# A change to a kernel

A Trainium2 kernel in raw Bass. Each change is traced through the code before it is run; then its result is given, and at the end why.

## The inputs

From the reference program:

~~~python
D_MODEL = 1024
BATCH = 1
SEQ = 512
DEPTH = 2
DEC_BATCH = 8
DEC_SEQ = 1
PAST_LEN = 1024
PAGE_SIZE = 128
N_EVEN = (DEPTH + 1) // 2
N_ODD = DEPTH // 2
D_CONV = D_MODEL // 2
CONV_W = 3
N_HEADS_B = 8
HEAD_DIM_B = (D_MODEL // 2) // N_HEADS_B
D_ATT = N_HEADS_B * HEAD_DIM_B
DILATED_PAIRS = ((128, 1), (512, 4), (2048, 16))
WINDOW_MAX = max(w for w, _ in DILATED_PAIRS)
ATT_BLOCK = 128
NEG_INF = -1e30
POOL_WINDOWS = (2, 4, 8, 16)
POOL_GROUP = D_MODEL // len(POOL_WINDOWS)
POOL_STATE = max(POOL_WINDOWS) - 1
PEER_HEADS = 8
PEER_QDIM = 256
PEER_HALF = PEER_QDIM // 2
N_KEYS = 128
N_EXPERTS = N_KEYS * N_KEYS
PEER_TOPK = 16
PEER_CHUNK = 256
NORM_EPS = 1e-6
kernel_name = 'hybrid_conv_dilated_pool_peer_step'
_drawn_inputs = setup_inputs
def setup_inputs(seed: int = 0) -> dict:
    key = jax.random.key(seed)
    ks = jax.random.split(key, 20)
    f32 = jnp.float32
    wb = min(WINDOW_MAX, PAST_LEN)
    def nrm(k, shape, scale):
        return jax.random.normal(k, shape, f32) * scale
    return {
        'x_prompt': nrm(ks[0], (BATCH, SEQ, D_MODEL), 1.0),
        'x_sample': nrm(ks[1], (DEC_BATCH, DEC_SEQ, D_MODEL), 1.0),
        'state_conv': nrm(ks[2], (N_EVEN, DEC_BATCH, CONV_W - 1, D_CONV), 1.0),
        'state_win_k': nrm(ks[3], (N_EVEN, DEC_BATCH, wb, N_HEADS_B, HEAD_DIM_B), 1.0),
        'state_win_v': nrm(ks[4], (N_EVEN, DEC_BATCH, wb, N_HEADS_B, HEAD_DIM_B), 1.0),
        'state_pool': nrm(ks[5], (N_ODD, DEC_BATCH, POOL_STATE, D_MODEL), 1.0),
        'norm_mix': 1.0 + nrm(ks[6], (DEPTH, D_MODEL), 0.1),
        'w_in_ab': nrm(ks[7], (N_EVEN, D_MODEL, 3 * D_CONV + 3 * D_ATT), D_MODEL ** -0.5),
        'conv_w': nrm(ks[8], (N_EVEN, CONV_W, D_CONV), 0.5),
        'w_out_ab': nrm(ks[9], (N_EVEN, D_CONV + D_ATT, D_MODEL), (D_CONV + D_ATT) ** -0.5),
        'pool_w': nrm(ks[10], (N_ODD, len(POOL_WINDOWS), POOL_GROUP, POOL_GROUP), POOL_GROUP ** -0.5),
        'pool_b': nrm(ks[11], (N_ODD, len(POOL_WINDOWS), POOL_GROUP), 0.01),
        'pool_scale': 1.0 + nrm(ks[12], (N_ODD, D_MODEL), 0.1),
        'norm_ffn': 1.0 + nrm(ks[13], (DEPTH, D_MODEL), 0.1),
        'peer_wq': nrm(ks[14], (DEPTH, D_MODEL, PEER_HEADS * PEER_QDIM), D_MODEL ** -0.5),
        'peer_subkeys': nrm(ks[15], (DEPTH, PEER_HEADS, 2, N_KEYS, PEER_HALF), PEER_HALF ** -0.5),
        'peer_u': nrm(ks[16], (DEPTH, N_EXPERTS, D_MODEL), D_MODEL ** -0.5),
        'peer_v': nrm(ks[17], (DEPTH, N_EXPERTS, D_MODEL), 0.2),
        'norm_final': 1.0 + nrm(ks[18], (D_MODEL,), 0.1),
    }
def setup_inputs(seed=0):
    import zlib
    import numpy as np
    out = dict(_drawn_inputs(seed))
    spreads = {}
    factors = {'pool_b': 6.141}
    for name, (base, spread) in spreads.items():
        noise = np.random.default_rng([zlib.crc32(name.encode()), seed]).standard_normal(out[name].shape)
        drawn = base * np.exp(spread * noise) if base else spread * noise
        out[name] = __import__('jax').numpy.asarray(drawn.astype(out[name].dtype))
    for name, factor in factors.items():
        out[name] = (out[name] * factor).astype(out[name].dtype)
    return out
~~~

## The kernel

This version passes the check below. Parts that the changes do not touch are left out, as marked.

~~~python
import concourse.bass as bass
from concourse import mybir
from concourse.alu_op_type import AluOpType as ALU
from contextlib import ExitStack
import math
f32 = mybir.dt.float32
u32 = mybir.dt.uint32
i32 = mybir.dt.int32
ACT = mybir.ActivationFunctionType
AX = mybir.AxisListType
P = 128
D = 1024
KD = D // P
SEQ = 512
T = SEQ // P
B = 8
L = 2
NH = 8
HD = 64
DA = NH * HD
CA = DA // P
PAST = 1024
PH = 8
HC = 2 * PH
NK = 128
NE = NK * NK
TOP = 16
# ... lines 28 to 35 stand in the diff
PS = max(POOL_W) - 1
WC = P
NW = 2
NW_FIRST = 4
BT = T // 2
BN = BT * P
HT_N = BN + B
NB = 5
ACC_BANKS = (6, 4)
SLOTS = 8
ROW = 2 * D
DVE_LAG = 3
ADD_AT = 3
LEAD = 6
RUN = 3
RUNS = 3
COPIED = 112 * RUN * RUNS
DIAGS = 4
SETS = 4
PAIRS = TOP // 2
LOW = PH * B
OLDER, OLDEST = 96, 32
NKV = 4
NS = 2 * P + 1
TASKS = T * PH + 1
NORMS = ((1, 2, 0), (1, 2, 0), (3, 4), (3, 4), (1, 2), (1, 2), (3, 4, 0), (3, 4, 0), (1,), (2,), (3,), (4,), (0,))
FINAL = 8
GAINS = range(2, FINAL)
GROW = 32
def has_sample(l, b):
    return (l, b) in ((0, 0), (1, 1))
REPEATED = ((1, 0), (1, 1))
OUTPUTS_AT = {9: (0,), 10: (1, 2), 11: (3, 4), 12: (5,), 13: (6,), 14: (7,)}
def whole_pieces(l, b):
    out = []
    e = 4 * l + 2 * b
# ... lines 72 to 80 stand in the diff
                out.append((("hT", e, j, half), 1))
        if has_sample(l, b):
            out.append((("hT", e, "s", 0), 1))
# ... lines 84 to 93 stand in the diff
            out.append((("kn", b, j), 1))
        out.append((("own",), 1))
        for j in range(BT):
            out.append((("vn", b, j), 1))
        out.append((("vs",), 1))
        for kind in ("attend", -1), ("exp", 0), ("count", 0):
            out.append(((kind[0], b, kind[1]), 1))
        gated = [("p", b, kind, c) for kind in "cxb" for c in range(CA)]
        for m in range(BT * NH + 1):
            out.append((("attend", b, m), 0.9))
            out.append((("exp", b, m + 1), 0.9))
            if m == 8:
                out.append((("scored_sample",), 1))
                out.append((("tails", b), 1))
            if m < 12:
                out.append((gated[m], 2.8))
            out.append((("count", b, m + 1), 0.9))
            if m < 8:
                out.append((("qrep", m), 1))
            elif m == 8:
                out.append((("weighed",), 0))
            else:
                if m == 9:
                    out.append((("weights",), 1))
                for n in OUTPUTS_AT.get(m, ()):
# ... lines 119 to 128 left out
    elif l == 0:
        transposed(e)
        for kind in "qk":
# ... lines 132 to 137 left out
        for kind in ("attend", -1), ("exp", 0), ("count", 0):
# ... lines 139 to 149 left out
        for half in range(2):
# ... lines 151 to 154 left out
    else:
# ... lines 156 to 163 left out
        if b == 1:
            out.extend([(("pl", b, BT, 0), 2), (("pl", b, BT, 1), 2)])
# ... lines 166 to 173 left out
    for hc in range(0, together, 2):
        out.extend([(("q", l, b, hc + 1), 2.8), (("sc", l, b, hc), 0.2), (("sc", l, b, hc + 1), 0.2),
# ... lines 176 to 186 left out
    for piece, n in whole_pieces(l, b):
        if piece[0] in ("p", "wo", "q"):
# ... lines 189 to 193 left out
def opening():
    todo = pieces(0, 0)
    n = [piece for piece, _ in todo].index(("sc", 0, 0, EARLY - 1)) + 1
    return [piece for piece, _ in todo[:n]], todo[n:]
AHEAD = TOP // 2
HALF = TOP // 2
def searched_at(task):
    return (task - 1) * TOP - AHEAD
def agenda():
    found = {}
    def spread(todo, start, end):
        scale = (end - start) / sum(n for _, n in todo)
        at = float(start)
        for piece, n in todo:
            found.setdefault(math.floor(at), []).append(piece)
            at += n * scale
    spread(opening()[1], -LEAD, 2.5 * TOP)
    for l, b, start, queries, end in ((0, 1, 2.5 * TOP, 12.8 * TOP, 19.8 * TOP), (1, 0, 20 * TOP, 28 * TOP, 33.8 * TOP),
                                      (1, 1, 34 * TOP, 44 * TOP, 51 * TOP)):
        todo = pieces(l, b)
        n = [piece for piece, _ in todo].index(("q", l, b, 0))
        spread(todo[:n], start, queries)
        spread(todo[n:], queries, end)
    for at, todo in found.items():
        for piece in todo:
            if piece[0] == "sc":
                l, b, hc = piece[1:]
                assert at + DVE_LAG < searched_at(l * TASKS + b * BT * PH + hc // 2), piece
    return found
AGENDA = agenda()
def closing():
# ... lines 225 to 234 stand in the diff
    return tau % TASKS == T * PH
def steps(tau):
    return PAIRS if is_sample(tau) else TOP
def first(tau):
    return tau * TOP - tau // TASKS * (TOP - PAIRS)
def places(tau, k):
    n = TOP // steps(tau)
    return range(k * n, (k + 1) * n)
def jobs_of(piece):
    kind = piece[0]
    if kind in ("hT", "p", "v", "kn", "vn", "vs", "wo", "wt", "skT", "pp", "pps", "pl", "q", "sc"):
        return [piece]
    if kind == "small":
        return [("conv_state",), ("conv_w",)]
    if kind == "own":
        return [("kns",), ("qns",)]
    if kind == "tails":
        return [("us",)] if piece[1] == 0 else [("utail",)]
    if kind == "attend":
        b, m = piece[1:]
        out = []
# ... lines 256 to 264 left out
    if kind in ("rep", "gain"):
# ... lines 266 to 271 left out
def all_pieces():
    return [piece for l in range(L) for b in range(2) for piece, _ in pieces(l, b)]
def chunk_list():
    return [piece for piece in all_pieces() if piece[0] in ("p", "v", "wo", "q")]
def pair_homes():
    chunks = chunk_list()
    cut = chunks.index(("q", 0, 0, 0)) // 2
    last, homes, after = {}, [], {}
    for n in range(len(chunks) // 2):
        usable = range(NW_FIRST if n < cut else NW)
        home = min(usable, key=lambda b: last.get(b, b - NW_FIRST))
# ... lines 283 to 285 left out
        homes.append((home, sum(h == home for h, _ in homes)))
# ... lines 287 to 297 left out
def build(nc, x_prompt, x_sample, state_conv, state_win_k, state_win_v, state_pool, norm_mix, w_in_ab,
# ... lines 299 to 303 left out
    with ctx:
        def sb(name, shape, dt=f32):
            return ctx.enter_context(nc.sbuf_tensor(name, shape, dt))
        def sem(name):
            return ctx.enter_context(nc.semaphore(name))
        X = sb("X", [P, T + 1, D])
        H = sb("H", [P, (T + 1) * D])
        Hv = H[:, :].rearrange("p (s d) -> p s d", d=D)
# ... lines 312 to 316 left out
        VN = sb("VN", [P, T, DA])
        YT = sb("YT", [P, KD, HT_N])
        SKT = sb("SKT", [P, HC, NK])
        G = sb("G", [P, D])
        ident = sb("ident", [P, P])
        COUNT = sb("COUNT", [P, T, P])
        MASKED = sb("MASKED", [P, T, P])
        POOL_CUR = sb("POOL_CUR", [P, NG, P])
        POOL_PREV = sb("POOL_PREV", [P, NG, P])
        POOL_FIRST = sb("POOL_FIRST", [P, NG, P])
        POOL_STATE_M = sb("POOL_STATE_M", [P, NG, B])
        POOL_NEW_M = sb("POOL_NEW_M", [P, NG, B])
        repeat = MASKED[0:B, 0, :]
        ones_row = X[GROW:GROW + 1, 0, 0:P]
        diag = sb("diag", [P, DIAGS, P])
        sel_b = sb("sel_b", [P, B])
        pidx = sb("pidx", [P, PAIRS], u32)
        pex = sb("pex", [P, PAIRS])
        ones = sb("ones", [P, 1])
        convw = sb("convw", [P, 3, CA])
        u_last = sb("u_last", [P, CA, 2])
# ... lines 338 to 344 stand in the diff
        snegm, sden, srden = (sb(name, [P, 1]) for name in ("snegm", "sden", "srden"))
        iota16 = sb("iota16", [P, TOP])
        W = sb("W", [P, 4 * 2 * NK])
        scw = W[:, 2 * NK:4 * NK].rearrange("p (c k) -> p c k", c=2)
        cand = W[:, 4 * NK:6 * NK]
        candw = W[:, 6 * NK:8 * NK]
        onehot = sb("onehot", [P, 2, TOP, TOP])
        sv = sb("sv", [P, 2, TOP])
        si = sb("si", [P, 2, TOP], u32)
        sif = sb("sif", [P, 2, TOP])
        ci = sb("ci", [P, TOP], u32)
        cij = sb("cij", [P, 2, TOP], u32)
        cijf = sb("cijf", [P, 2, TOP])
        picked = sb("picked", [P, 2, TOP])
        cs = sb("cs", [P, SETS, TOP])
        ncs = sb("ncs", [P, SETS])
        idx = sb("idx", [P, SETS, TOP], u32)
        ex = sb("ex", [P, SETS, TOP])
        exsum = sb("exsum", [P, SETS])
        rsum = sb("rsum", [P, 2])
        dots = sb("dots", [P, SETS, TOP])
# ... lines 366 to 368 left out
        hrep = (H[:, BT * D + D:BT * D + 2 * D], KT[:, :, :].rearrange("p c n -> p (c n)")[:, 0:D])
# ... lines 370 to 384 left out
        vT = X[:, 3:5, :].rearrange("p s d -> p (s d)")[:, 0:CA * HT_N].rearrange("p (c n) -> p c n", c=CA)
# ... lines 386 to 409 left out
        UW = BN + 2
# ... lines 411 to 416 left out
        S = H[:, 3 * D:4 * D].rearrange("p (a n) -> p a n", a=2)
        PT = H[:, 4 * D:5 * D].rearrange("p (a n) -> p a n", a=2)
# ... lines 419 to 422 left out
        pT = [SC[:, b * BT * HC * NK:b * BT * HC * NK + BT * D].rearrange("p (t c n) -> p t c n", t=BT, c=KD)
              for b in range(2)]
        prev_rows = YTf[:, 2 * HT_N + 4 * NK:2 * HT_N + 4 * NK + D]
# ... lines 426 to 430 left out
        pstate = HTf[:, 0:D]
        SCt = SC[:, 0:T * HC * NK].rearrange("p (t h k) -> p t h k", t=T, h=HC)
        sc64 = SC[:, T * HC * NK:T * HC * NK + 2 * NK]
        dist = COUNT[:, :, :].bitcast(i32)
# ... lines 435 to 444 left out
        HOMES, AFTER = pair_homes()
        PSUM = ctx.enter_context(nc.psum_tensor("PSUM", [P, 8, 512], f32))
        bank_full = [sem(f"bank_full{b}") for b in range(NB)]
        bank_emptied = [sem(f"bank_emptied{b}") for b in range(NB)]
        x_loaded = sem("x_loaded")
        x2_loaded = sem("x2_loaded")
        g_loaded = sem("g_loaded")
        small_loaded = sem("small_loaded")
        sk_loaded = sem("sk_loaded")
        w_loaded = [sem(f"w_loaded{n}") for n in range(NW_FIRST)]
        kv_loaded = [sem(f"kv_loaded{n}") for n in range(NKV)]
        pool_loaded = sem("pool_loaded")
        sample_moved = [sem(f"sample_moved{n}") for n in range(2)]
        repeat_ready = sem("repeat_ready")
        own_stored = sem("own_stored")
        tail_stored = sem("tail_stored")
        state_loaded = sem("state_loaded")
        stored = sem("stored")
        pool_stored = sem("pool_stored")
        kstage_stored = [sem(f"kstage_stored{n}") for n in range(2)]
        cache_copied = [sem(f"cache_copied{n}") for n in range(2)]
# ... lines 466 to 471 stand in the diff
        own_weighed = sem("own_weighed")
        max_ready = sem("max_ready")
        exp_ready = sem("exp_ready")
        probs_ready = sem("probs_ready")
        y_done = sem("y_done")
        y_normed = sem("y_normed")
        k_scored = sem("k_scored")
        so_done = sem("so_done")
        sy_masked = sem("sy_masked")
        sy_done = sem("sy_done")
        sy_moved = sem("sy_moved")
        sprobs_ready = sem("sprobs_ready")
        smax_ready = sem("smax_ready")
        sexp_ready = sem("sexp_ready")
        landed = [sem(f"landed{s}") for s in range(SLOTS)]
        ring_cleared = sem("ring_cleared")
        prev_saved = sem("prev_saved")
        dot_done = sem("dot_done")
        v_freed = sem("v_freed")
        idx_ready = sem("idx_ready")
        cs_ready = sem("cs_ready")
# ... lines 493 to 504 left out
        def wait_emptied(eng, name):
            b, use = JOBS[name]
            eng.wait_ge(bank_emptied[b], use + 1)
        def task(l, i, h):
# ... lines 509 to 515 left out
        def rows_by(e, n=None):
            return sum(len(slots) for slots in NORMS[:e]) + (len(NORMS[e]) if n is None else n)
# ... lines 518 to 526 left out
        def _(sp):
# ... lines 528 to 531 left out
            def load_pair(n):
# ... lines 533 to 535 left out
                elif piece[0] == "v":
                    src = w_in_ab[0, (5 * CA + piece[2]) // 2]
                elif piece[0] == "wo":
# ... lines 539 to 543 left out
            def load_norm(e):
                if e:
                    sp.wait_ge(rows_normed, rows_by(e - 1))
                src = norm_final.unsqueeze(0) if e == FINAL else (norm_ffn if e % 2 else norm_mix)[e // 4:e // 4 + 1, :]
                if e in GAINS:
                    sp.dma_start(G[GROW:GROW + 1, :], src).then_inc(g_loaded, 16)
                else:
                    sp.dma_start(G[:], src.to_broadcast([P, D])).then_inc(g_loaded, 16)
# ... lines 552 to 562 left out
            def front(piece):
# ... lines 564 to 567 left out
                if kind == "normed" and piece[2] == len(NORMS[piece[1]]) - 1:
# ... lines 569 to 595 left out
                if kind == "so" and piece[1] in (4, 5):
                    t = BT + piece[1] - 4
                    wait_full(sp, ("vs",))
                    sp.dma_start(X[:, t + 1, :], x_prompt[0, t * P:(t + 1) * P, :]).then_inc(x2_loaded, 16)
# ... lines 600 to 614 left out
                if piece == ("squares", 4, 0):
# ... lines 616 to 620 left out
                    sp.dma_start(pscale, pool_scale[0:1, :].to_broadcast([P, D])).then_inc(pool_loaded, 16)
                    sp.dma_start(pbias, pool_b.rearrange("o g n -> o (g n)").to_broadcast([P, D])).then_inc(pool_loaded, 16)
                if piece == ("squares", 6, 0):
                    wait_full(sp, ("q", 1, 0, HC - 1))
                    sp.dma_start(pstate[0:B * PS, :], state_pool[0].rearrange("b j n -> (b j) n")).then_inc(state_loaded, 16)
                if piece == ("normed", 6, len(NORMS[6]) - 1):
                    sp.dma_start(pool_prompt[0, 0, :, :], Hv[P - PS:P, T, :]).then_inc(pool_stored, 16)
                    sp.dma_start(pool_sample[0, :, PS - 1, :], Hv[0:B, 0, :]).then_inc(pool_stored, 16)
            for t in range(BT):
                sp.dma_start(X[:, t + 1, :], x_prompt[0, t * P:(t + 1) * P, :]).then_inc(x_loaded, 16)
            sp.wait_ge(consts, 1)
            sp.dma_start(X[0:B, 0, :], x_sample.rearrange("b s d -> (b s) d")).then_inc(x_loaded, 16)
# ... lines 633 to 637 left out
            for piece in all_pieces():
                front(piece)
            for t in range(T):
                sp.wait_ge(rows_normed, rows_by(FINAL + t))
                store(y_prompt[0, t * P:(t + 1) * P, :], Hv[:, t + 1, :])
            sp.wait_ge(rows_normed, rows_by(FINAL + T))
            store(y_sample.rearrange("b s d -> (b s) d"), Hv[0:B, 0, :])
# ... lines 645 to 652 left out
        def _(pool):
            made = [0]
            def step(ins):
                made[0] += 1
                ins.then_inc(pool_consts, 1)
                pool.wait_ge(pool_consts, made[0])
# ... lines 659 to 710 left out
        def _(pe):
# ... lines 712 to 819 left out
            def pooled(b, j, half):
                t = b * BT + j
                out = open_bank(("pp", b, j, half))
                before = prev_rows if (b, j) == (1, 0) else Hv[:, t, :]
                for c in range(4):
# ... lines 825 to 828 left out
                    last = nc.tensor.matmul(o_, Hv[:, t + 1, cols], (POOL_CUR if t else POOL_FIRST)[:, g, :],
# ... lines 830 to 835 left out
            def pooled_sample():
                pe.wait_ge(state_loaded, 16)
                out = open_bank(("pps",))
                for ch in range(KD):
# ... lines 840 to 843 left out
                    last = nc.tensor.matmul(o_, Hv[0:B, 0, ch * P:(ch + 1) * P], POOL_NEW_M[0:B, g, :],
# ... lines 845 to 860 left out
            def repeat_gain(e):
                pe.wait_ge(g_loaded, 16 * (e + 1))
                for half in range(2):
                    out = open_bank(("gain", e, half))
                    close_bank(nc.tensor.matmul(out[:, :], ones_row, G[GROW:GROW + 1, half * 512:(half + 1) * 512],
                                                start=True, stop=True), ("gain", e, half))
            def repeat_rows(l):
                if l == 0:
                    pe.wait_ge(repeat_ready, 1)
                    pe.wait_ge(dot_done, first(task(0, BT + 1, 0)))
                for half in range(2):
                    out = open_bank(("rep", l, half))
                    close_bank(nc.tensor.matmul(out[:, :], repeat, Hv[0:B, 0, half * 512:(half + 1) * 512],
                                                start=True, stop=True), ("rep", l, half))
            def front(piece):
# ... lines 876 to 878 left out
                if kind == "hT":
                    e, j, half = piece[1:]
                    if j == "s":
                        pe.wait_ge(rows_normed, rows_by(e))
                        transposes(piece, B, chunks(Hv[0:B, 0, :], KD))
                    else:
                        pe.wait_ge(rows_normed, rows_by(e, j + 1))
                        slot = NORMS[e][j]
                        transposes(piece, P, chunks(Hv[:, slot, half * 512:(half + 1) * 512]))
                if kind == "small":
# ... lines 889 to 972 left out
                if kind == "gain":
# ... lines 974 to 995 left out
            def accumulate(n, tau, k, out_n, opens, closes):
                use = first(tau) + k
                pe.wait_ge(diag_ready, use + 1)
                for half in range(2):
                    last = nc.tensor.matmul(PSUM[0:out_n, accumulator(n) + half, :], diag[:, use % DIAGS, 0:out_n],
                                            rows[:, use % SLOTS, D + half * 512:D + half * 512 + 512],
# ... lines 1002 to 1004 left out
            def wait_accumulator(n):
# ... lines 1006 to 1008 left out
                elif n:
                    pe.wait_ge(acc_added, min(n, max(n - 1, 1)))
            def front_at(tau, k):
                for place in places(tau, k):
                    for piece in AGENDA.get(tau * TOP + place, ()):
                        front(piece)
            pe.wait_ge(pool_consts, 2)
            for piece in opening()[0]:
                front(piece)
            for at in range(-LEAD, 0):
                for piece in AGENDA.get(at, ()):
                    front(piece)
            for l in range(L):
                for i in range(T):
                    n = unit(l, i)
                    wait_accumulator(n)
                    for h in range(PH):
                        for k in range(TOP):
                            accumulate(n, task(l, i, h), k, P, h == 0, h == PH - 1)
                            front_at(task(l, i, h), k)
# ... lines 1029 to 1035 left out
        def _(act):
            def copy_out(name, out, src, scale=1.0):
                wait_full(act, name)
                emptied(nc.scalar.activation(out, src, ACT.Copy, scale=scale), name)
            def wide(name, n=4, width=P):
                return bank(name)[:, 0:n * width].rearrange("p (c n) -> p c n", c=n)
            def two_tiles(piece, n=P):
                return bank(piece)[:, 0:BT * n].rearrange("p (t n) -> p t n", t=BT)
            def attend(b, m):
                n = BT * NH
                if m >= 1:
                    w = (b * BT + (m - 1) // NH + 1) * P
                    if m >= 3:
                        act.wait_ge(y_done, b * n + m - 2)
                    copy_out(("pT", b, m - 1), PT[:, (m - 1) % 2, 0:w], bank(("pT", b, m - 1))[:, 0:w])
                if (m >= 2 and (m - 2) % NH == NH - 1) or m == n:
                    j = (m - 2) // NH
                    copy_out(("yT", b, j), YT[:, CA:2 * CA, j * P:(j + 1) * P], wide(("yT", b, j)))
            def exponentials(b, m):
                w = (b * BT + m // NH + 1) * P
                act.wait_ge(max_ready, b * BT * NH + m + 1)
                nc.scalar.activation(S[:, m % 2, 0:w], S[:, m % 2, 0:w], ACT.Exp,
# ... lines 1058 to 1063 stand in the diff
                        copy_out(piece, HT[:, :, BN:HT_N], wide(piece, KD, B))
                    else:
                        copy_out(piece, HT[:, 4 * half:4 * half + 4, j * P:(j + 1) * P], wide(piece))
                if kind == "skT":
                    copy_out(piece, SKT[:, 4 * piece[2]:4 * piece[2] + 4, :], wide(piece))
                if kind == "p" and piece[2] in "cqk":
                    b, k, c = piece[1:]
                    big, small, scale = {"c": (uT[:, c, 2:UW], c_s, 1.0), "q": (qT[:, c, :], qT_s, HD ** -0.5),
                                         "k": (KT[:, c, b * BN:(b + 1) * BN], kT_s, 1.0)}[k]
                    wait_full(act, piece)
                    last = nc.scalar.activation(big, bank(piece)[:, 0:BN], ACT.Copy, scale=scale)
                    if b == 0:
                        last = nc.scalar.activation(small[:, c, :], bank(piece)[:, BN:HT_N], ACT.Copy, scale=scale)
                    emptied(last, piece)
                if kind == "v":
                    b, c = piece[1:]
                    cols = slice(c * P, (c + 1) * P)
                    copy_out(piece, VN[:, b * BT:(b + 1) * BT, cols], two_tiles(piece))
                if kind == "p" and piece[2] == "v":
                    copy_out(piece, vT[:, piece[3], :], bank(piece)[:, 0:HT_N])
                if kind == "vn":
# ... lines 1085 to 1113 left out
                if kind == "gain":
                    for half in range(2):
                        name = ("gain", piece[1], half)
# ... lines 1117 to 1127 left out
            def gates(par, tau):
                act.wait_ge(cs_ready, tau + 1)
                nc.scalar.activation(ex[:, par, :], cs[:, par, :], ACT.Exp, bias=ncs[:, par:par + 1],
                                     accum_out=exsum[:, par:par + 1]).then_inc(gates_exp, 1)
            chained = [0]
            def chain(ins):
                chained[0] += 1
                ins.then_inc(act_chain, 1)
                act.wait_ge(act_chain, chained[0])
            def diagonal(tau, k):
                use, st = first(tau) + k, tau % SETS
                column = slice(k, k + 1)
                selector, n = (sel_b[:], B) if is_sample(tau) else (ident[:], P)
                weight = pex[:, column] if is_sample(tau) else ex[:, st, column]
                if k == 0:
                    act.wait_ge(weights_ready, tau + 1)
                act.wait_ge(dot_done, use + 1)
                chain(nc.scalar.activation(act_h[:, st, column], dots[:, st, column], ACT.Gelu))
                chain(nc.scalar.activation(gate[:, st, column], act_h[:, st, column], ACT.Copy, scale=weight))
                if use >= DIAGS:
                    act.wait_ge(v_freed, use - DIAGS + 1)
                nc.scalar.activation(diag[:, use % DIAGS, 0:n], selector, ACT.Copy,
                                     scale=gate[:, st, column]).then_inc(diag_ready, 1)
# ... lines 1151 to 1156 stand in the diff
                front(piece)
            gates(0, 0)
            for at in range(-LEAD, -1):
                for piece in AGENDA.get(at, ()):
                    front(piece)
            for tau in range(L * TASKS):
                for k in range(steps(tau)):
# ... lines 1164 to 1169 stand in the diff
            def step(ins):
                chain["n"] += 1
                ins.then_inc(dve_chain, 1)
# ... lines 1173 to 1202 stand in the diff
            step(V.memset(ones_row, 1.0))
            step(V.memset(ss[:], 1.0))
            step(V.memset(ones[:], 1.0))
            step(V.memset(sc64[:], 0.0))
# ... lines 1207 to 1213 stand in the diff
            V.tensor_copy(sel[0:B, :, :], ident[0:B, 0:B].unsqueeze(2).to_broadcast([B, B, P])).then_inc(sel_ready, 1)
            step(V.tensor_reduce(sel_b[:], ident[:].rearrange("p (h b) -> p b h", b=B),
                                 AX.X, ALU.add))
            step(V.tensor_reduce(by_sample, ident[0:B * NH, 0:B * NH].rearrange("p (b h) -> p b h", b=B),
                                 AX.X, ALU.add))
            def attention_consts():
                dve.wait_ge(pool_consts, 5)
                t0 = S[:, 0, :].rearrange("p (a b) -> p a b", a=T)
                t1 = S[:, 1, :].rearrange("p (a b) -> p a b", a=T)
                t2 = PT[:, 0, :].rearrange("p (a b) -> p a b", a=T)
                ti = PT[:, 1, :].rearrange("p (a b) -> p a b", a=T).bitcast(i32)
                step(V.tensor_scalar(t0, dist, 128, None, ALU.is_le))
                for mask in (3, 15):
                    step(V.tensor_scalar(ti, dist, mask, None, ALU.bitwise_and))
                    step(V.tensor_scalar(t1, ti, 0, None, ALU.is_equal))
                    step(V.tensor_tensor(t0, t0, t1, ALU.add))
                step(V.tensor_scalar(t2, dist, 0, None, ALU.is_ge))
                step(V.tensor_tensor(COUNT[:], t0, t2, ALU.mult))
                step(V.tensor_scalar(MASKED[:], COUNT[:], 0.0, NEG, ALU.is_equal, ALU.mult))
                step(V.memset(rden[:], 0.0))
                step(V.memset(den[:], 0.0))
# ... lines 1235 to 1241 left out
            def pool_matrix(g):
                w = POOL_W[g]
                dve.wait_ge(pool_consts, POOL_STEPS)
                step(V.tensor_scalar(window, tplus1, float(w), None, ALU.min))
                step(V.reciprocal(window, window))
# ... lines 1247 to 1277 left out
            def convolved(b, c):
# ... lines 1279 to 1287 left out
                step(V.scalar_tensor_tensor(out=y, in0=uT[:, c, 1:BN + 1], scalar=convw[:, 1, c:c + 1], in1=y,
                                            op0=ALU.mult, op1=ALU.add))
                step(V.scalar_tensor_tensor(out=y, in0=uT[:, c, 2:UW], scalar=convw[:, 2, c:c + 1], in1=y,
                                            op0=ALU.mult, op1=ALU.add))
                if b == 0:
                    step(V.tensor_scalar(ys, conv_st[:, c, :, 0], convw[:, 0, c:c + 1], None, ALU.mult))
                    step(V.scalar_tensor_tensor(out=ys, in0=conv_st[:, c, :, 1], scalar=convw[:, 1, c:c + 1], in1=ys,
                                                op0=ALU.mult, op1=ALU.add))
                    step(V.scalar_tensor_tensor(out=ys, in0=u_s[:, c, :], scalar=convw[:, 2, c:c + 1], in1=ys,
                                                op0=ALU.mult, op1=ALU.add))
# ... lines 1298 to 1302 left out
            def masked_scores(b, m):
# ... lines 1304 to 1308 left out
                emptied(V.tensor_tensor(S[:, m % 2, 0:n], bank(("s", b, m))[:, 0:n],
                                        MASKED[:, T - 1 - t:T, :].rearrange("p a b -> p (a b)"), ALU.add), ("s", b, m))
                wait_emptied(dve, ("s", b, m))
                step(V.tensor_reduce(negm[:, m % 2:m % 2 + 1], S[:, m % 2, 0:n], AX.X, ALU.max))
                V.tensor_scalar(negm[:, m % 2:m % 2 + 1], negm[:, m % 2:m % 2 + 1], -1.0, None, ALU.mult).then_inc(max_ready, 1)
            def counted(b, m):
# ... lines 1315 to 1318 left out
                V.tensor_tensor_reduce(out=S[:, m % 2, 0:n], in0=S[:, m % 2, 0:n],
                                       in1=COUNT[:, T - 1 - t:T, :].rearrange("p a b -> p (a b)"), scale=1.0, scalar=0.0,
                                       op0=ALU.mult, op1=ALU.add, accum_out=den[:, t % 2, h:h + 1]).then_inc(probs_ready, 1)
            def attention_normed(t):
                dve.wait_ge(probs_ready, (t + 1) * NH)
                step(V.reciprocal(rden[:, t % 2, :], den[:, t % 2, :]))
# ... lines 1325 to 1334 left out
            def sample_scored(b):
# ... lines 1336 to 1342 left out
                V.tensor_reduce(S_all[:, :, b, :], prod.rearrange("p (t h d) -> p t h d", t=2, h=NH), AX.X,
                                ALU.add).then_inc(k_scored, 1)
            def own_score():
# ... lines 1346 to 1348 left out
                step(V.tensor_reduce(own_scores, qk_own[0:B, :].rearrange("p (h d) -> p h d", h=NH), AX.X, ALU.add))
                V.tensor_tensor(own_column.rearrange("p (b h) -> p b h", b=B), own_scores.unsqueeze(1).to_broadcast([B, B, NH]),
                                ident[0:B, 0:B].unsqueeze(2).to_broadcast([B, B, NH]), ALU.mult).then_inc(own_scored, 1)
            def sample_maximum():
                R = B * NH
                wait_full(dve, ("ssT",))
                step(V.tensor_reduce(snegm[0:R, :], bank(("ssT",))[0:R, 0:NS], AX.X, ALU.max))
                V.tensor_scalar(snegm[0:R, :], snegm[0:R, :], -1.0, None, ALU.mult).then_inc(smax_ready, 1)
            def sample_probs():
                R = B * NH
                dve.wait_ge(sexp_ready, 1)
                emptied(V.tensor_tensor_reduce(out=SP_[0:R, :], in0=SP_[0:R, :], in1=times, scale=1.0, scalar=0.0,
                                               op0=ALU.mult, op1=ALU.add, accum_out=sden[0:R, :]), ("ssT",))
                wait_emptied(dve, ("ssT",))
                step(V.reciprocal(srden[0:R, :], sden[0:R, :]))
# ... lines 1364 to 1385 left out
            def projected(b, j, half):
                piece = ("wt", b, j, half)
                slot, n = (0, B) if j == "s" else (b * BT + j + 1, P)
                row = X[0:n, slot, half * 512:(half + 1) * 512]
                wait_full(dve, piece)
                emptied(V.tensor_tensor(row, bank(piece)[0:n, :], row, ALU.add), piece)
# ... lines 1392 to 1394 left out
            def pool_added(b, j, half):
                piece = ("pl", b, j, half)
                s, n = (b * BT + j + 1, P) if j < BT else (0, B)
                cols = slice(half * 512, (half + 1) * 512)
                out = bank(piece)[0:n, :]
                wait_full(dve, piece)
                dve.wait_ge(pool_loaded, 48)
                step(V.tensor_tensor(out, out, pbias[0:n, cols], ALU.add))
                step(V.tensor_tensor(out, out, pscale[0:n, cols], ALU.mult))
                emptied(V.tensor_tensor(X[0:n, s, cols], out, X[0:n, s, cols], ALU.add), piece)
                wait_emptied(dve, piece)
            def key_scores(l, b, hc):
                piece = ("sc", l, b, hc)
                h = hc // 2
                wait_full(dve, piece)
                last = V.tensor_copy(SCt[:, b * BT:(b + 1) * BT, hc, :],
                                     bank(piece)[:, 0:BN].rearrange("p (t k) -> p t k", t=BT))
                if has_sample(l, b):
                    if h >= 2 or l:
                        dve.wait_ge(sample_moved[h % 2], 32 * (PH // 2 * l + h // 2))
                    last = V.tensor_copy(sc_s[0:B, h % 2, hc % 2, :], bank(piece)[0:B, BN:BN + NK])
                emptied(last, piece)
# ... lines 1417 to 1434 stand in the diff
                    conv_consts()
                    attention_consts()
                if piece[0:2] == ("wo", 0) and piece[2] < NG:
                    pool_matrix(piece[2])
                if kind == "own":
                    own_score()
                if kind == "p" and piece[2] == "x":
                    conv_input(piece[1], piece[3])
                if kind == "p" and piece[2] == "b":
                    convolved(piece[1], piece[3])
                if kind == "attend":
                    attend(*piece[1:])
                if kind == "count" and piece[2] < BT * NH:
                    counted(*piece[1:])
                if kind == "qrep":
                    sample_scored(piece[1])
                if kind == "scored_sample":
                    sample_maximum()
                if kind == "weighed":
                    sample_probs()
                if kind == "weights":
# ... lines 1456 to 1467 left out
                if piece == ("mixed", 0):
                    dve.wait_ge(rows_normed, rows_by(4))
                    V.tensor_copy(prev_rows, Hv[:, BT, :]).then_inc(prev_saved, 1)
# ... lines 1471 to 1473 left out
            def search(part, src, st, offset, paired):
# ... lines 1475 to 1490 left out
                if part == 5:
                    step(V.max_index(si[:, 1, 8:16], sv[:, 1, 8:16], scw[:, 1, :]))
                    step(V.tensor_tensor(sums, sv[:, 0, :].unsqueeze(2).to_broadcast([P, TOP, TOP]),
                                         sv[:, 1, :].unsqueeze(1).to_broadcast([P, TOP, TOP]), ALU.add))
# ... lines 1495 to 1513 left out
                if part == 12:
                    step(V.tensor_reduce(picked[:], onehot[:], AX.X, ALU.add))
                    step(V.tensor_scalar(picked[:, 0, :], picked[:, 0, :], float(NK), float(offset), ALU.mult, ALU.add))
                if part == 13 and paired:
                    V.tensor_tensor(pidx[0:LOW, :], pairs(picked[:, 0, :], True), pairs(picked[:, 1, :], True), ALU.add)
                    V.tensor_tensor(pidx[LOW:P, :], pairs(picked[:, 0, :], False), pairs(picked[:, 1, :], False),
                                    ALU.add).then_inc(idx_ready, 1)
                elif part == 13:
                    V.tensor_tensor(idx[:, st, :], picked[:, 0, :], picked[:, 1, :], ALU.add).then_inc(idx_ready, 1)
            def product(tau, row, k):
                use = first(tau) + k
                u = rows[:, use % SLOTS, 0:D]
                dve.wait_ge(landed[use % SLOTS], 16 * (use // SLOTS + 1))
                V.tensor_tensor_reduce(out=u, in0=u, in1=row, scale=1.0, scalar=0.0, op0=ALU.mult, op1=ALU.add,
                                       accum_out=dots[:, tau % SETS, k:k + 1]).then_inc(dot_done, 1)
# ... lines 1529 to 1531 left out
            def weigh(tau):
# ... lines 1533 to 1535 left out
                step(V.reciprocal(total, exsum[:, st:st + 1]))
# ... lines 1537 to 1542 left out
            Xf = X[:, :, :].rearrange("p s d -> p (s d)")
            def add_unit(n):
                l, i = divmod(n, T + 1)
                tau, at, m = (sample_task(l), 0, B) if i == T else (task(l, i, PH - 1), (i + 1) * D, P)
                dve.wait_ge(v_freed, first(tau) + steps(tau))
                for half in range(2):
                    out = Xf[0:m, at + half * 512:at + half * 512 + 512]
                    last = V.tensor_tensor(out, PSUM[0:m, accumulator(n) + half, :], out, ALU.add)
                last.then_inc(acc_added, 1)
            NT = 2 * NK
            def search_step(at):
                n, part = divmod(at, TOP)
                l, place = divmod(n, TASKS)
                if n >= L * TASKS:
                    return
                if part == 0:
                    if place == T * PH:
                        sample_placed(l)
                    elif place % (BT * PH) < PH:
                        h = place % PH
                        wait_emptied(dve, ("sc", l, place // (BT * PH), 2 * h))
                if part == 3 and place < T * PH and place % (BT * PH) < PH:
                    wait_emptied(dve, ("sc", l, place // (BT * PH), 2 * (place % PH) + 1))
                search(part, SC[:, place * NT:(place + 1) * NT], n % SETS, l * NE, place == T * PH)
            def between(tau, k):
                l, place = divmod(tau, TASKS)
                if k == ADD_AT and tau and place % PH == 0:
                    add_unit(unit(l, place // PH) - 1)
# ... lines 1571 to 1573 left out
                for piece in AGENDA.get(tau * TOP + k - DVE_LAG, ()):
                    front(piece)
                for piece in CLOSING.get((tau, k), ()):
                    front(piece)
            for piece in opening()[0][2 * len(NORMS[0]) + 1:]:
                front(piece)
# ... lines 1580 to 1584 left out
                        wait_emptied(dve, ("skT", 0, j))
                    dve.wait_ge(own_stored, 48)
                    dve.sem_inc(ring_cleared, 1)
                    for at in range(3, TOP):
                        search_step(at)
            for at in range(TOP, TOP + AHEAD):
                search_step(at)
            weigh(0)
            for at in range(-LEAD, -DVE_LAG):
                for piece in AGENDA.get(at, ()):
                    front(piece)
            for l in range(L):
                for i in range(T):
                    for h in range(PH):
                        for k in range(TOP):
                            product(task(l, i, h), Hv[:, i + 1, :], k)
                            between(task(l, i, h), k)
                tau = sample_task(l)
                for half in range(2):
                    wait_emptied(dve, ("rep", l, half))
                for k in range(PAIRS):
# ... lines 1606 to 1616 stand in the diff
        "norm_final"]
_OUTS = [("y_prompt", (1, SEQ, D)), ("y_sample", (B, 1, D)), ("conv_prompt", (1, 1, 2, DA)),
         ("conv_sample", (1, B, 2, DA)), ("win_k_prompt", (1, SEQ, DA)), ("win_k_sample", (1, B, PAST, DA)),
         ("win_v_prompt", (1, SEQ, DA)), ("win_v_sample", (1, B, PAST, DA)),
         ("pool_prompt", (1, 1, PS, D)), ("pool_sample", (1, B, PS, D))]
def kernel(**inputs):
    import numpy as _np
    import concourse.bacc as _bacc
    from concourse.bass_utils import run_bass_kernel_spmd as _run
    nc = _bacc.Bacc("TRN2", target_bir_lowering=False, num_devices=1, dynamic_dma_scratch_size=4096)
    arrays, args = {}, []
    for name in _INS:
        if name == "peer_uv":
            a = _np.concatenate([inputs["peer_u"], inputs["peer_v"]], axis=-1)
        else:
            a = _np.ascontiguousarray(inputs[name])
        if name in ("state_win_k", "state_win_v"):
            a = a.reshape(1, B, PAST, DA)
        if name in ("w_in_ab", "w_out_ab", "peer_wq"):
            a = _np.ascontiguousarray(a.reshape(len(a), KD, P, -1, 2, WC).transpose(0, 3, 2, 4, 1, 5))
        if name == "peer_subkeys":
# ... lines 1638 to 1646 left out
    out = {name: r.results[0][f"out_{name}"] for name, _ in _OUTS}
# ... lines 1648 to 1651 left out
    return tuple(out[name] for name, _ in _OUTS)
~~~

## The check

Each version is built for the chip and then run in the instruction-level simulator with its race detector on. The run must end, and the outputs must be finite and agree with the reference within bounds. A version can fail by a data race, a semaphore race, a deadlock, NaN or inf, wrong values, a read of memory that it has not written, or a refusal by the build. The simulator fills memory that was never written with NaN and refuses most reads of bytes that still belong to an earlier tile. The race detector takes semaphore waits and drains, with what follows from them, as order. Queue order serves between TensorE's matmuls and transposes, except in the row-tile case below; on another engine it does not order a compute instruction's write after an earlier compute instruction's read, whatever the distance. It also counts as data races, when nothing orders them, two engines on one PSUM bank and 32-partition quadrant, reads included; two matmuls from different row tiles of one tiling mode into one bank and quadrant; and two Pool instructions in which different Q7 cores both read or both write the same 16 partitions, the cores being counted from each operand's start partition. A wait on an engine's compute instruction covers its earlier compute instructions. Most reads of SBUF or PSUM bytes last written under another tensor's name are refused, padding included.

## Change 1, to the kernel above

~~~diff
--- before.py
+++ after.py
@@ -28,8 +28,6 @@
 EPS = 1e-6
 NEG = -1e30
 LOWEST = -3.0e38
-ROOT_SEED = float(0x5f3759df)
-ROOT_STEPS = 3
 POOL_W = (2, 4, 8, 16)
 NG = len(POOL_W)
 GW = D // NG
@@ -72,9 +70,10 @@
     def norm(e):
         if e in GAINS:
             out.append((("gain", e), 1.5))
-        out.extend((("squares", e, n), 1) for n in range(len(NORMS[e])))
-        out.append((("root", e), 1))
-        out.extend((("normed", e, n), 1) for n in range(len(NORMS[e])))
+        n = 1 if l == 0 else 0.4
+        out.extend((("squares", e, j), n) for j in range(len(NORMS[e])))
+        out.append((("root", e), n))
+        out.extend((("normed", e, j), n) for j in range(len(NORMS[e])))
     def transposed(e):
         for j in range(BT):
             for half in range(2):
@@ -84,10 +83,11 @@
     norm(e)
     if (l, b) == (0, 0):
         transposed(e)
-        out.append((("small",), 1))
         for kind in "qk":
             for c in range(CA):
                 out.append((("p", b, kind, c), 2.8))
+            if kind == "q":
+                out.append((("small",), 1))
         for c in range(CA):
             out.append((("p", b, "v", c), 2.8))
         for j in range(BT):
@@ -225,10 +225,10 @@
     found = {}
     for t in range(T):
         task = min(TASKS + (t + 1) * PH + 1, L * TASKS - 1)
-        found[task, 8] = [("squares", FINAL + t, 0)]
-        found[task, 10] = [("root", FINAL + t)]
-        if t < T - 1:
-            found[task, 12] = [("normed", FINAL + t, 0)]
+        late = 4 if t == 0 else 0
+        found[task, 8 + late] = [("squares", FINAL + t, 0)]
+        found[task, 9 + late] = [("root", FINAL + t)]
+        found[task + (t == 0), 4 if t == 0 else 12] = [("normed", FINAL + t, 0)]
     return found
 CLOSING = closing()
 def is_sample(tau):
@@ -338,7 +338,6 @@
         pT_s = sb("pT_s", [P, KD, B])
         ss = sb("ss", [P, T + 1])
         rstd = sb("rstd", [P, T + 1])
-        root_t = sb("root_t", [P, T + 1])
         negm = sb("negm", [P, 2])
         den = sb("den", [P, 2, NH])
         rden = sb("rden", [P, 2, NH])
@@ -466,6 +465,8 @@
         pool_consts = sem("pool_consts")
         consts = sem("consts")
         dve_chain = sem("dve_chain")
+        squares_ready = sem("squares_ready")
+        root_ready = sem("root_ready")
         rows_normed = sem("rows_normed")
         sel_ready = sem("sel_ready")
         own_scored = sem("own_scored")
@@ -1058,6 +1059,9 @@
                                      bias=negm[:, m % 2:m % 2 + 1]).then_inc(exp_ready, 1)
             def front(piece):
                 kind = piece[0]
+                if kind == "root":
+                    act.wait_ge(squares_ready, piece[1] + 1)
+                    nc.scalar.activation(rstd[:], ss[:], ACT.Sqrt).then_inc(root_ready, 1)
                 if kind == "hT":
                     e, j, half = piece[1:]
                     if j == "s":
@@ -1151,6 +1155,8 @@
             def between(tau, place):
                 if place == 2 and tau + 1 < L * TASKS:
                     gates((tau + 1) % SETS, tau + 1)
+                for piece in CLOSING.get((tau, place), ()):
+                    front(piece)
                 for piece in AGENDA.get(tau * TOP + place - 1, ()):
                     front(piece)
             for piece in opening()[0]:
@@ -1164,6 +1170,7 @@
                     diagonal(tau, k)
                     for place in places(tau, k):
                         between(tau, place)
+            front(("root", FINAL + T))
         @block.vector
         def _(dve):
             chain = {"n": 0}
@@ -1173,30 +1180,27 @@
                 dve.wait_ge(dve_chain, chain["n"])
             V = nc.vector
             def squares(e, j):
-                s = NORMS[e][j]
-                n = P if s else B
+                slot = NORMS[e][j]
+                n = P if slot else B
                 chain["n"] += 1
-                V.tensor_tensor_reduce(out=Hv[0:n, s, :], in0=X[0:n, s, :], in1=X[0:n, s, :], scale=1.0 / D,
-                                       scalar=EPS, op0=ALU.mult, op1=ALU.add,
-                                       accum_out=ss[0:n, s:s + 1]).then_inc(dve_chain, 1)
-            def root():
-                dve.wait_ge(dve_chain, chain["n"])
-                step(V.tensor_scalar(rstd[:].bitcast(i32), ss[:].bitcast(i32), -0.5, ROOT_SEED, ALU.mult, ALU.add))
-                for _ in range(ROOT_STEPS):
-                    step(V.tensor_tensor(root_t[:], rstd[:], rstd[:], ALU.mult))
-                    step(V.scalar_tensor_tensor(out=root_t[:], in0=root_t[:], scalar=-0.5, in1=ss[:],
-                                                op0=ALU.mult, op1=ALU.mult))
-                    step(V.scalar_tensor_tensor(out=rstd[:], in0=root_t[:], scalar=1.5, in1=rstd[:],
-                                                op0=ALU.add, op1=ALU.mult))
+                V.tensor_tensor_reduce(out=Hv[0:n, slot, :], in0=X[0:n, slot, :], in1=X[0:n, slot, :], scale=1.0,
+                                       scalar=0.0, op0=ALU.mult, op1=ALU.add,
+                                       accum_out=ss[0:n, slot:slot + 1]).then_inc(dve_chain, 1)
+                if j == len(NORMS[e]) - 1:
+                    dve.wait_ge(dve_chain, chain["n"])
+                    V.tensor_scalar(ss[:], ss[:], 1.0 / D, EPS, ALU.mult, ALU.add).then_inc(squares_ready, 1)
             def normed_rows(e, j):
-                if j == 0 and e in GAINS:
-                    for half in range(2):
-                        wait_emptied(dve, ("gain", e, half))
-                elif j == 0:
-                    dve.wait_ge(g_loaded, 16 * (min(e, FINAL) + 1))
-                s = NORMS[e][j]
-                n = P if s else B
-                V.scalar_tensor_tensor(out=Hv[0:n, s, :], in0=X[0:n, s, :], scalar=rstd[0:n, s:s + 1],
+                if j == 0:
+                    dve.wait_ge(root_ready, e + 1)
+                    step(V.reciprocal(rstd[:], rstd[:]))
+                    if e in GAINS:
+                        for half in range(2):
+                            wait_emptied(dve, ("gain", e, half))
+                    else:
+                        dve.wait_ge(g_loaded, 16 * (min(e, FINAL) + 1))
+                slot = NORMS[e][j]
+                n = P if slot else B
+                V.scalar_tensor_tensor(out=Hv[0:n, slot, :], in0=X[0:n, slot, :], scalar=rstd[0:n, slot:slot + 1],
                                        in1=G[0:n, :], op0=ALU.mult, op1=ALU.mult).then_inc(rows_normed, 1)
             V.memset(X[:, 0, :], 0.0).then_inc(consts, 1)
             dve.wait_ge(consts, 1)
@@ -1207,7 +1211,6 @@
             dve.wait_ge(x_loaded, 16 * (BT + 1))
             for j in range(len(NORMS[0])):
                 squares(0, j)
-            root()
             for j in range(len(NORMS[0])):
                 normed_rows(0, j)
             dve.wait_ge(pool_consts, 2)
@@ -1417,18 +1420,15 @@
             def front(piece):
                 kind = piece[0]
                 if kind == "squares" and piece[2] == 0:
-                    if piece[1] == 2:
+                    if piece[1:] == (2, 0):
                         dve.wait_ge(x2_loaded, 16 * BT)
-                    if piece[1] == 3:
+                    if piece[1:] == (3, 0):
                         dve.wait_ge(tail_stored, 16)
-                    if piece[1] == 7:
+                    if piece[1:] == (7, 0):
                         dve.wait_ge(pool_stored, 32)
                     if piece[1] >= FINAL:
                         dve.wait_ge(acc_added, unit(1, piece[1] - FINAL) + 1)
-                if kind == "squares":
                     squares(*piece[1:])
-                if kind == "root":
-                    root()
                 if kind == "normed":
                     normed_rows(*piece[1:])
                 if kind == "small":
@@ -1606,11 +1606,9 @@
                     product(tau, hrep[l], k)
                     for place in places(tau, k):
                         between(tau, place)
-            normed_rows(FINAL + T - 1, 0)
             add_unit(unit(1, T))
             dve.wait_ge(acc_added, unit(1, T + 1))
             squares(FINAL + T, 0)
-            root()
             normed_rows(FINAL + T, 0)
 _INS = ["x_prompt", "x_sample", "state_conv", "state_win_k", "state_win_v", "state_pool", "norm_mix", "w_in_ab",
         "conv_w", "w_out_ab", "pool_w", "pool_b", "pool_scale", "norm_ffn", "peer_wq", "peer_subkeys", "peer_uv",
~~~

### Trace

1. The diff hunk by hunk.
 - Constants: `ROOT_SEED` and `ROOT_STEPS` go.
 - Constants aside, `norm(e)`: the same pieces in the same order, the squares, root and normed pieces with weight 1 for layer 0 and 0.4 for layer 1.
 - `whole_pieces`, (0,0): `("small",)` moves from before the "q" chunks to after them.
 - `closing`: the final norms move to other places, and `normed` for the last tile enters the table.
 - SBUF: `root_t` [128, 5] goes.
 - Semaphores: `squares_ready` and `root_ready` are new.
 - ScalarE `front`: a "root" piece waits `squares_ready` and writes `rstd` from `ss` by Sqrt.
 - ScalarE `between` now runs `CLOSING`, and a last `front(("root", FINAL + T))` follows the task loop.
 - VectorE: `squares` accumulates plain sums and, on the last slot of a norm, scales `ss` and increments `squares_ready`. `root()` goes. `normed_rows` waits `root_ready` and takes a reciprocal.
 - VectorE opening: the `root()` call goes.
 - VectorE `front`: tuple comparisons, and the lines `if kind == "squares":` and the root dispatch are removed.
 - VectorE tail: the explicit `normed_rows(FINAL + T - 1, 0)` and `root()` go.

2. Space and names. One small tile is removed and none added. No remaining printed line names `root_t`, `ROOT_SEED` or `ROOT_STEPS`. The two semaphores are made in `build` before the engine blocks use them. Nothing here stops a build.

3. Is the new ScalarE instruction legal? `nc.scalar.activation(rstd[:], ss[:], ACT.Sqrt)` takes fp32 SBUF operands of [128, 5], and the Trainium skill's ScalarE page lists Sqrt among its functions. All of `ss` was written by `step(V.memset(ss[:], 1.0))`. Slots outside the current norm are repeatedly mapped to ss/1024 + 1e-6, which stays positive, so neither the root nor the reciprocal gives NaN.

4. Opening norm, e = 0. `NORMS[0]` is (1, 2, 0). The direct loop calls `squares(0, 0)`, `squares(0, 1)`, `squares(0, 2)`. At j = 2 the condition `j == len(NORMS[e]) - 1` holds, the engine waits for its chain, and the `tensor_scalar` takes `squares_ready` to 1. ScalarE runs `for piece in opening()[0]: front(piece)`, meets ("root", 0), waits for 1 and makes `root_ready` 1. `normed_rows(0, 0)` waits for `root_ready >= 1` and continues. The VectorE opening slice skips 2·3 + 1 = 7 pieces, exactly the three squares, the root and the three normed pieces. Norm 0 works.

5. Can `ss` or `rstd` race between the two engines? The next norm's squares write `ss` only after `normed_rows` of this norm waited on `root_ready`, which follows the Sqrt's read. The next Sqrt writes `rstd` only after a `squares_ready` increment by a VectorE instruction later than the rows that read `rstd`; a wait covers that engine's earlier instructions. The reciprocal is wrapped in `step`, so the rows see its result. The exchange is ordered, provided every norm delivers its increment.

6. Does every later norm deliver it? Later norms come through VectorE `front`. After the change the lines read `if kind == "squares" and piece[2] == 0:`, then the waits at one deeper level, then `squares(*piece[1:])`. The header is a context line, unchanged. The removed line was `if kind == "squares":`, which stood at the header's level and owned the call. The call keeps its deeper indentation, level with `if piece[1] >= FINAL:`, so it now belongs to the header with `piece[2] == 0`.

7. Consequence by hand for e = 1, `NORMS[1] = (1, 2, 0)`. `norm` emits ("squares", 1, 0), ("squares", 1, 1), ("squares", 1, 2), ("root", 1), then three normed pieces. VectorE handles the first: `squares(1, 0)` has j = 0, and the last index is 2, so no `squares_ready` increment. The other two fail `piece[2] == 0`, and no other printed branch calls `squares` for them. `squares_ready` stays at 1.

8. Who waits on it? ScalarE at ("root", 1) executes `act.wait_ge(squares_ready, piece[1] + 1)`, that is >= 2. VectorE at ("normed", 1, 0) executes `dve.wait_ge(root_ready, e + 1)`, that is >= 2, and `root_ready` is 1 until that Sqrt runs. VectorE cannot pass to a later norm, and ScalarE cannot pass its wait. The only printed increment of `squares_ready` is in `squares`.

9. Could norm 1's call site be among the omitted lines? Even so, e = 2 is emitted by the printed `norm(e)` with e = 4·0 + 2·1. `NORMS[2]` is (3, 4): `squares(2, 0)` has j = 0 against a last index of 1, and ("squares", 2, 1) is dropped. The same two waits then stay unmet at 3. Norms 4 to 7 have two or three slots and would suffer likewise. Only norms 8 to 12, with one slot each, would increment, and they lie behind the block.

10. Could something fail before that? The moved `("small",)` still precedes the "x" and "b" chunks, the printed users of the convolution in VectorE's `front`. Its jobs are listed by `jobs_of` from the same pieces, so the engines see one order. The bodies for its loads are partly left out and settle nothing more.

11. The closing table. For t = 0 the task is 33 + 9 = 42, with squares at place 12, root at 13 and normed at (43, 4). For t = 3 the task is min(66, 65) = 65, with places 8, 9 and 12, all reached through `places`. The last norm has its direct `squares(FINAL + T, 0)` and ScalarE's trailing root. These are consistent, but never reached.

12. Weighing. The lost squares calls are certain on every schedule and bite at the second norm. Stale sums would otherwise give wrong values, but the missing increment stops both engines first. The forecast is a deadlock: ScalarE on `squares_ready >= 2` and VectorE on `root_ready >= 2`.

Verdict before the run: it deadlocks (chance of passing: 3 in 100).

### Result

The version deadlocked.

~~~text
DeadlockException: Deadlock detected!
simulate(): machine quiescent with 14 timeline(s) still parked — deadlock:
  Core 0: DVE waits for ACT, ACT waits for DVE.
  Core 0: DVE is stuck at I-19271 (Reciprocal, kernel.py:1195): root_ready (Sem140) is 1 and must be >= 2. ACT I-10851 (Activation, kernel.py:1064) would add 1, but ACT is stuck at it; 11 more instructions would add to it.
  Core 0: ACT is stuck at I-10851 (Activation, kernel.py:1064): squares_ready (Sem139) is 1 and must be >= 2. DVE I-2359
~~~

## Trying a fix

Steps 6 to 8 found it: DVE's Reciprocal sees `root_ready` at 1 against 2, ACT's Activation sees `squares_ready` at 1 against 2; the DVE end is cut. The repair must call `squares` for every slot; widening the header suffices, since its tuple comparisons already name slot 0.

~~~diff
--- before.py
+++ after.py
@@ -1420,5 +1420,5 @@
             def front(piece):
                 kind = piece[0]
-                if kind == "squares" and piece[2] == 0:
+                if kind == "squares":
                     if piece[1:] == (2, 0):
                         dve.wait_ge(x2_loaded, 16 * BT)
~~~

Every slot now reaches `squares`, so the last slot of each norm delivers its increment, 13 in all, and each Sqrt and Reciprocal wait can be met. The load and store waits still run only at slot 0. The remaining risk is a cycle through the lagged agenda places or the closing table, which the first block hid; VectorE still reaches the squares without needing a later ScalarE step in the printed lines. Chance of passing: 90 in 100.

The patched version passed the check.

The run confirms that with the widened header both engines pass every norm and the outputs agree; it was not run on a chip. The patch cures the fault, adds no wait, gives up no part of the change, and the printed lines show no other place to mend. "Slot 0" in the cause and the forecast should read index j = 0: the first slot of `NORMS[2]` is 3.

## Why change 1 failed

The deciding rule comes from the code: a wait for a count needs enough increments, and here the one increment per norm depends on the call for the last j. A chip would hang too, since the Trainium skill's page on hangs gives an unsatisfiable set of semaphore waits as a cause (not run).

Before the change, a separate header called `squares` for every j, and `root` ran on VectorE with no cross-engine wait.

The trace in hindsight. Step 6 decided it by reading the indentation of the call left in place, and steps 7 and 8 carried the counts to the two waits. Step 7 took for granted that norm 1 is emitted, though the printed `norm(e)` in `whole_pieces` is shown without its calls for odd e; step 9 raised that doubt and covered it with norm 2, whose slots are (3, 4). The message places the stop at norm 1. Step 10 left the loads behind the moved `("small",)` open for want of printed lines, and step 11 could only call the closing table consistent; the patched version keeps both and passed the check.

To carry over. When an edit merges or deletes one of two adjacent `if` headers, check which header now owns each indented line left below, and count how often a call that carries a semaphore increment still runs.
